# A change to a kernel

A Trainium2 kernel in Tile. Each change is traced through the code before it is run; then its result is given, and at the end why.

## The inputs

From the reference program:

~~~python
D_MODEL = 1024
BATCH = 1
SEQ = 512
DEPTH = 2
N_EVEN = (DEPTH + 1) // 2
N_ODD = DEPTH // 2
GLA_HEADS = 4
GLA_DK = 64
GLA_DV = 128
GLA_GATE_RANK = 16
GLA_GATE_TAU = 16.0
GLA_CHUNK = 64
DSA_HEADS = 4
DSA_HEAD_DIM = 128
IDX_HEADS = 8
IDX_DIM = 64
DSA_TOPK = 256
POOL_WINDOWS = (2, 4, 8, 16)
POOL_GROUPS = 4
POOL_CH = 128
SB_HEADS = 4
SB_HEAD_DIM = 128
BLOCK_Q = 128
ROPE_THETA = 10000.0
NORM_EPS = 1e-6
D_FF = ((8 * D_MODEL + 3 * 256 - 1) // (3 * 256)) * 256
AB_SPLITS = (GLA_HEADS * GLA_DK, GLA_HEADS * GLA_DK, GLA_HEADS * GLA_DV, GLA_GATE_RANK,
             GLA_HEADS * GLA_DV,
             DSA_HEADS * DSA_HEAD_DIM, DSA_HEADS * DSA_HEAD_DIM, DSA_HEADS * DSA_HEAD_DIM,
             IDX_HEADS * IDX_DIM, IDX_DIM, IDX_HEADS)
AB_IN = sum(AB_SPLITS)
D_MIX_AB = GLA_HEADS * GLA_DV + DSA_HEADS * DSA_HEAD_DIM
CD_SPLITS = (POOL_GROUPS * POOL_CH, SB_HEADS * SB_HEAD_DIM, SB_HEADS * SB_HEAD_DIM,
             SB_HEADS * SB_HEAD_DIM)
~~~

The reference program's inputs, by name, type and shape:

~~~text
x: float32 [1, 512, 1024]
c: float32 [1, 1024]
positions: int32 [1, 512]
ada_w: float32 [2, 1024, 6144]
ada_b: float32 [2, 6144]
mix_norm: float32 [2, 1024]
ffn_norm: float32 [2, 1024]
ffn_w1: float32 [2, 1024, 5632]
ffn_w2: float32 [2, 2816, 1024]
ab_w_in: float32 [1, 1024, 3672]
gla_gate_up: float32 [1, 16, 256]
gla_gate_b: float32 [1, 256]
gla_out_norm: float32 [1, 128]
dsa_q_norm: float32 [1, 128]
dsa_k_norm: float32 [1, 128]
ab_w_out: float32 [1, 1024, 1024]
cd_w_in: float32 [1, 1024, 2048]
pool_w: float32 [1, 4, 128, 128]
pool_scale: float32 [1, 512]
sb_q_norm: float32 [1, 128]
sb_k_norm: float32 [1, 128]
cd_w_out: float32 [1, 1024, 1024]
~~~

## The kernel

This version passes the check below. Parts that the changes do not touch are left out, as marked.

~~~python
import math
import numpy as np
import concourse.bass as bass
import concourse.tile as tile
from concourse import mybir
from concourse._compat import with_exitstack
F32 = mybir.dt.float32
F32R = mybir.dt.float32r
BF16 = mybir.dt.bfloat16
I32 = mybir.dt.int32
AF = mybir.ActivationFunctionType
ALU = mybir.AluOpType
PSUM = bass.MemoryType.PSUM
P = 128
T = 512
D = 1024
KD = D // P
NTB = T // P
FF = 2816
# ... lines 20 to 28 left out
def _consts():
    parts = []
    def add(name, a):
        a = np.broadcast_to(np.asarray(a, np.float32), (P, np.asarray(a).shape[-1]))
        KC[name] = (sum(q.shape[1] for q in parts), a.shape[1])
        parts.append(a)
    i = np.arange(P)
    add("ident", np.eye(P))
    add("ones", np.ones((P, P)))
    half = 10000.0 ** (-(np.arange(64) / 64))
    add("frow", half[None, :])
    q = 10000.0 ** (-(np.arange(32) / 32))
    col = q[i % 32] * np.where(i % 64 < 32, -1.0, 1.0)
    add("fcol", col[:, None])
    add("halfpi", np.full((1, 1), math.pi / 2))
    add("addmask", np.where(i[None, :] <= i[:, None], 0.0, NEG))
    add("topmask", np.where(i[None, :] <= i[:, None], 0.0, FLOOR))
    gm = ((i[:, None] <= i[None, :]) & (i[:, None] // 64 == i[None, :] // 64)).astype(np.float32)
    add("gmask", np.concatenate([gm, gm], axis=1))
    add("strict", (i[:, None] < i[None, :]).astype(np.float32))
    add("tri", (i[:, None] >= i[None, :]).astype(np.float32))
    add("sel", np.stack([i < 64, i >= 64], axis=1))
    t = np.arange(16)
    add("icnt", np.concatenate([1.0 / np.minimum(t + 1.0, w) for w in (2, 4, 8, 16)])[None, :])
    return np.ascontiguousarray(np.concatenate(parts, axis=1).astype(np.float32))
_KC = _consts()
# ... lines 55 to 61 stand in the diff
    G = nc.gpsimd
    mm = nc.tensor.matmul
    const = ctx.enter_context(tc.tile_pool(name="const", bufs=1))
    rawp = ctx.enter_context(tc.tile_pool(name="rawp", bufs=2))
    adap = ctx.enter_context(tc.tile_pool(name="adap", bufs=2))
    wp = ctx.enter_context(tc.tile_pool(name="wp", bufs=4))
    hp = ctx.enter_context(tc.tile_pool(name="hp", bufs=4))
    gatep = ctx.enter_context(tc.tile_pool(name="gatep", bufs=1))
    heap = ctx.enter_context(tc.tile_pool(name="heap", bufs=HEAP))
    tiny = ctx.enter_context(tc.tile_pool(name="tiny", bufs=8))
    pp = ctx.enter_context(tc.tile_pool(name="pp", bufs=8, space=PSUM))
    ET = mybir.EngineType
    MANUAL = {ET.PE, ET.Activation, ET.DVE, ET.Pool}
    ctx.enter_context(tc.manual_schedule(engines={ET.PE}))
    uid = [0]
    def nm(s):
        uid[0] += 1
        return f"{s}_{uid[0]}"
    def slot(dt=F32, w=512, name="s"):
        return heap.tile([P, w], dt, tag="s", name=nm(name))
    def bank(name="b"):
        return pp.tile([P, 512], F32, tag="b", name=nm(name))
    def small(w=1, name="t"):
        return tiny.tile([P, w], F32, tag=f"t{w}", name=nm(name))
    def ada_tile():
        return adap.tile([P, 1024], F32, tag="ada", name=nm("ada"))
    def raw_tile():
        return rawp.tile([P, 2048], F32, tag="raw", name=nm("raw"))
    def whl(w=1024):
        return (wp.tile([P, w], F32R, tag="whi", name=nm("whi")),
                wp.tile([P, w], F32R, tag="wlo", name=nm("wlo")))
    lo_eng = [nc.vector]
    def split(hi, lo, src):
        act(hi, src, AF.Copy)
        lo_eng[0].tensor_tensor(lo, src, hi, op=ALU.subtract)
    def mm3(ps, ah, al, bh, bl, first, last):
        mm(ps, ah, bh, start=first, stop=False)
        mm(ps, ah, bl, start=False, stop=False)
        mm(ps, al, bh, start=False, stop=last)
    def mm3_late(ps, ops):
        n = len(ops)
        for i, (ah, al, bh, bl, w_is_a) in enumerate(ops):
            mm(ps, ah, bh, start=i == 0, stop=False)
            mm(ps, *((ah, bl) if w_is_a else (al, bh)), start=False, stop=False)
        for i, (ah, al, bh, bl, w_is_a) in enumerate(ops):
            mm(ps, *((al, bh) if w_is_a else (ah, bl)), start=False, stop=i == n - 1)
# ... lines 108 to 111 left out
    kt = const.tile([P, kc.shape[1]], F32, name="kt")
    K0 = 2 * P + 66
    nc.scalar.dma_start(kt[:, 0:K0], kc[:, 0:K0])
    prmT = const.tile([P, P + 9], F32, name="prmT")
    nc.scalar.dma_start(prmT, prm)
    prm2T = prmT[:, P:P + 9]
    def K(name):
        o, w = KC[name]
        return kt[:, o:o + w]
    ident = K("ident")
    ones = K("ones")
# ... lines 123 to 125 left out
    G.memset(nhalf, -0.5)
    act(cond, craw, AF.Silu)
    condz = const.tile([P, 8, 32], F32, name="condz")
    G.memset(condz, 0.0)
    V.tensor_copy(condz[:, :, 0:1], cond.unsqueeze(2))
    craw2 = const.tile([P, 16], F32, name="craw2")
    for r in (0, 64):
        nc.gpsimd.dma_start(craw2[r:r + 64], c[0].rearrange("(p j) -> p j", j=16))
    act(cond2, craw2, AF.Silu)
    xh = [[None, None] for _ in range(NTB)]
    def load_x(eng):
        for tb in range(NTB):
            for n in range(2):
                xh[tb][n] = slot(name="x")
                eng.dma_start(xh[tb][n], x[0, tb * P:(tb + 1) * P, n * 512:(n + 1) * 512])
# ... lines 141 to 149 stand in the diff
    MAGIC = 12582912.0
    LIM = 3.1415925
    def sincos(ang, sin_out, cos_out, shape3=None):
        w = ang.shape[-1]
        k = slot(w=w, name="rk")
        V.tensor_scalar(k, ang, 1.0 / (2 * math.pi), MAGIC, ALU.mult, ALU.add)
        yield
        V.tensor_scalar(k, k, -MAGIC, None, ALU.add)
        yield
        for cc in (C1, C2, C3):
            V.scalar_tensor_tensor(ang, k, -cc, ang, ALU.mult, ALU.add)
            yield
        V.tensor_scalar(ang, ang, LIM, -LIM, ALU.min, ALU.max)
        act(sin_out, ang, AF.Sin)
        act(k, ang, AF.Abs)
        act(cos_out, k, AF.Sin, bias=K("halfpi"), scale=-1.0)
        yield
    def ada_mm(ps, rows, j0, j1):
        for j in range(j0, j1):
            g = j % 4
            mm(ps[32 * g:32 * g + 32, :], condz[:, j, :], rows[j], start=j < 4, stop=j >= 4)
    def ada_strip(l, s, acc2, lag):
        src = ada_w[l].rearrange("(p j) n -> p j n", j=8)
        for n in range(2):
            acc = slot(name="acc")
            for q in range(2):
                c0 = s * D + n * 512 + q * 256
                rows = []
                for h in range(2):
                    rt = ada_tile().rearrange("p (j n) -> p j n", j=4)
                    tc.keep_in_program_order(nc.sync.dma_start(rt, src[:, 4 * h:4 * h + 4, c0:c0 + 256]))
                    rows += [rt[:, j] for j in range(4)]
                for _ in range(lag):
                    yield
                ps = bank("ad")
                ada_mm(ps[:, 0:256], rows, 0, 8)
                act(acc[:, q * 256:(q + 1) * 256], ps[:, 0:256], AF.Copy)
            acc2.append(acc)
    def ada_cols(l, s, acc2):
        ps = bank("ac")
        for k in range(8):
            mm(ps[:, k:k + 1], acc2[k // 4][:, (k % 4) * P:(k % 4 + 1) * P], ones[:, 0:1],
               start=True, stop=True)
        V.tensor_tensor(adaT[:, l, s * 8:s * 8 + 8], ps[:, 0:8],
                        prmT[:, l * 48 + s * 8:l * 48 + s * 8 + 8], op=ALU.add)
    def ada_amul(l, which):
        V.scalar_tensor_tensor(amul[:, l, which, :], adaT[:, l, 8 + 24 * which:16 + 24 * which], 1.0,
                               prmT[:, 96 + 16 * which + l * 8:104 + 16 * which + l * 8],
                               ALU.add, ALU.mult)
    def ada_mm(ps, rows, j0, j1):
        for j in range(j0, j1):
            g = j % 4
            mm(ps[32 * g:32 * g + 32, :], condz[:, j, :], rows[j], start=j < 4, stop=j >= 4)
    def ada_strip(l, s, acc2, lag):
        src = ada_w[l].rearrange("(p j) n -> p j n", j=8)
        for n in range(2):
            acc = slot(name="acc")
            for q in range(2):
                c0 = s * D + n * 512 + q * 256
                rows = []
                for h in range(2):
                    rt = ada_tile().rearrange("p (j n) -> p j n", j=4)
                    tc.keep_in_program_order(nc.sync.dma_start(rt, src[:, 4 * h:4 * h + 4, c0:c0 + 256]))
                    rows += [rt[:, j] for j in range(4)]
                for _ in range(lag):
                    yield
                ps = bank("ad")
                ada_mm(ps[:, 0:256], rows, 0, 8)
                act(acc[:, q * 256:(q + 1) * 256], ps[:, 0:256], AF.Copy)
            acc2.append(acc)
    def ada_cols(l, s, acc2):
        ps = bank("ac")
        for k in range(8):
            mm(ps[:, k:k + 1], acc2[k // 4][:, (k % 4) * P:(k % 4 + 1) * P], ones[:, 0:1],
               start=True, stop=True)
        V.tensor_tensor(adaT[:, l, s * 8:s * 8 + 8], ps[:, 0:8],
                        prmT[:, l * 48 + s * 8:l * 48 + s * 8 + 8], op=ALU.add)
    def ada_amul(l, which):
        V.scalar_tensor_tensor(amul[:, l, which, :], adaT[:, l, 8 + 24 * which:16 + 24 * which], 1.0,
                               prmT[:, 96 + 16 * which + l * 8:104 + 16 * which + l * 8],
# ... lines 230 to 237 left out
    def ada_vec(l, s, acc2):
        src = ada_w[l].rearrange("(p j) n -> p j n", j=8)
        for n in range(2):
            c0 = s * D + n * 512
            st = {}
            def begin(c0=c0, st=st):
                st["acc"], st["b"] = slot(name="acc"), slot(name="abrow")
                nc.scalar.dma_start(st["b"][0:1], ada_b[l:l + 1, c0:c0 + 512])
            def load(rt, j, c0=c0):
                tc.keep_in_program_order(nc.sync.dma_start(rt, src[:, j, c0:c0 + 512]))
            def end(st=st):
                acc, b = st["acc"], st["b"]
                V.tensor_tensor(acc[0:1], acc[0:1], b[0:1], op=ALU.add)
                hi, lo = slot(F32R, name="acchi"), slot(F32R, name="acclo")
                V.tensor_copy(hi, acc)
                V.tensor_tensor(lo, acc, hi, op=ALU.subtract)
# ... lines 254 to 256 left out
    def ada_pair(l, s0, acc2):
        src = ada_w[l].rearrange("(p j) n -> p j n", j=16)
        for n in range(2):
            st = {}
            def begin(st=st):
                st["acc"] = slot(name="acc")
                acc2.append(st["acc"])
            def load(rt, j, n=n):
                for v in range(2):
                    c0 = (s0 + v) * D + n * 512
                    tc.keep_in_program_order(nc.sync.dma_start(rt[64 * v:64 * v + 64], src[:, j, c0:c0 + 512]))
            for j in range(16):
                yield j, 16, cond2, st, begin, load, lambda: None
    def ada_stream(rows, ahead=8, per=2):
        rows = list(rows)
        tiles = []
        def fetch(i):
            if i < len(rows):
                tiles.append(slot(name="ar"))
                rows[i][5](tiles[i], rows[i][0])
# ... lines 277 to 280 left out
        for i, (j, nj, cnd, st, begin, _, end) in enumerate(rows):
            if j == 0:
                begin()
                V.tensor_scalar(st["acc"], tiles[i], cnd[:, 0:1], None, ALU.mult)
            else:
                V.scalar_tensor_tensor(st["acc"], tiles[i], cnd[:, j:j + 1], st["acc"], ALU.mult, ALU.add)
# ... lines 287 to 291 left out
    def pair_fin(l, s0, acc2):
        ps = bank("ac")
        for k in range(8):
            mm(ps[:, 2 * k:2 * k + 2], acc2[k // 4][:, (k % 4) * P:(k % 4 + 1) * P], K("sel"),
               start=True, stop=True)
        at = slice(s0 * 8, s0 * 8 + 16)
        V.tensor_tensor(adaT[:, l, at].rearrange("p (v k) -> p k v", v=2),
                        ps[:, 0:16].rearrange("p (k v) -> p k v", v=2),
                        prmT[:, l * 48 + s0 * 8:l * 48 + s0 * 8 + 16].rearrange("p (v k) -> p k v", v=2),
# ... lines 301 to 306 left out
    def gate_bcast(acc2):
        g = gatep.tile([P, D], F32, tag="g", name=nm("gate"))
        for n in range(2):
            ps = bank("gb")
            for i in range(2):
                mm(ps, onesr, acc2[n][i], start=i == 0, stop=i == 1)
            act(g[:, n * 512:(n + 1) * 512], ps, AF.Copy)
        return g
    def rstd(dst, src, n, inv):
        G.tensor_scalar(dst, src, inv, EPS, ALU.mult, ALU.add)
        G.tensor_tensor(dst, dst, nhalf[:, 0:n], op=ALU.pow)
    def norm_tb(tb):
        ss = small(2, "ss")
        for n in range(2):
            junk = slot(BF16, name="junk")
            act(junk, xh[tb][n], AF.Square, accum_out=ss[:, n:n + 1])
        r = small(1, "r")
        G.tensor_tensor(r, ss[:, 0:1], ss[:, 1:2], op=ALU.add)
        rstd(r, r, 1, 1.0 / D)
        xn = [slot(name="xn"), slot(name="xn")]
        for n in range(2):
            V.tensor_scalar(xn[n], xh[tb][n], r, None, ALU.mult)
        return xn
    class H:
        pass
    def new_h():
        h = H()
        h.hi = [hp.tile([P, 2, T], F32R, tag="hhi", name=nm("hhi")) for _ in range(4)]
        h.lo = [hp.tile([P, 2, T], F32R, tag="hlo", name=nm("hlo")) for _ in range(4)]
        h.f = {}
        return h
    def h_k(h, l, which, xns, k, t0, hi_act):
        w = P * len(xns)
        tp = bank("tp")
        for i, xn in enumerate(xns):
            nc.tensor.transpose(tp[:, i * P:(i + 1) * P], xn[k // 4][:, (k % 4) * P:(k % 4 + 1) * P], ident)
        if which:
            if k % 2 == 0:
                h.f[k // 2, t0 // 256] = slot(name="hf").rearrange("p (k t) -> p k t", k=2)
            h32 = h.f[k // 2, t0 // 256][:, k % 2]
        else:
            h32 = slot(w=w, name="h32")
        act(h32, tp[:, 0:w], AF.Identity, scale=amul[:, l, which, k:k + 1],
            bias=adaT[:, l, which * 24 + k:which * 24 + k + 1])
        hi = h.hi[k // 2][:, k % 2, t0:t0 + w]
        lo = h.lo[k // 2][:, k % 2, t0:t0 + w]
        if hi_act:
            act(hi, h32, AF.Copy)
        else:
            V.tensor_copy(hi, h32)
        V.tensor_tensor(lo, h32, hi, op=ALU.subtract)
    def hT(h, k, a, b):
        return h.hi[k // 2][:, k % 2, a:b], h.lo[k // 2][:, k % 2, a:b]
    def load_cols(w, c0, n):
        rt = raw_tile()
        r3 = rt[:, 0:8 * n].rearrange("p (k n) -> p k n", k=8)
        nc.sync.dma_start(r3, w.rearrange("(k p) n -> p k n", p=P)[:, :, c0:c0 + n])
        return r3
    def cols_tile(r3, j):
        hi, lo = whl()
# ... lines 367 to 370 left out
    def load_rows(w, k0, nk, c0, n):
        rt = raw_tile()
        r3 = rt[:, 0:nk * n].rearrange("p (k n) -> p k n", k=nk)
        nc.sync.dma_start(r3, w[k0 * P:(k0 + nk) * P, c0:c0 + n].rearrange("(k p) n -> p k n", p=P))
        return r3
    def f1(ps, w3, h, a, b, M=P, late=False):
        if late:
            mm3_late(ps, [(w3[0][:, k, 0:M], w3[1][:, k, 0:M]) + hT(h, k, a, b) + (True,) for k in range(KD)])
            return
        for k in range(KD):
            hh, hl = hT(h, k, a, b)
            mm3(ps, w3[0][:, k, 0:M], w3[1][:, k, 0:M], hh, hl, k == 0, k == KD - 1)
    def f1_pair(w, c0, h):
        r3 = load_cols(w, c0, 256)
        res = []
        for j in range(2):
            w3 = cols_tile(r3, j)
            ps = bank("f1")
# ... lines 389 to 391 left out
    def f2_weights(w, c0):
        ws = []
        for q in range(2):
            r3 = load_rows(w, 4 * q, 4, c0, 512)
            for j in range(2):
                hi, lo = whl()
# ... lines 398 to 401 left out
    def f2_mm(ps, ws, h, tb, k0, k1):
        for k in range(k0, k1):
            hh, hl = hT(h, k, tb * P, (tb + 1) * P)
            hi, lo = ws[k // 2]
            s = slice((k % 2) * 512, (k % 2 + 1) * 512)
            mm3(ps, hh, hl, hi[:, s], lo[:, s], k == 0, k == KD - 1)
    def f2(w, c0, h, done):
        ws = f2_weights(w, c0)
        for half in range(2):
            tbs = (2 * half, 2 * half + 1)
            pss = [bank("f2") for _ in tbs]
# ... lines 413 to 419 left out
    class Pend:
# ... lines 421 to 428 left out
        def over(self, g):
            for _ in g:
# ... lines 431 to 435 left out
        V.tensor_tensor(xh[tb][n], xh[tb][n], tmp, op=ALU.add)
    def out_weights(w, half):
        ws = []
        for q in range(2):
            r3 = load_rows(w, 4 * half + 2 * q, 2, 0, D)
            for j in range(2):
                hi, lo = whl()
# ... lines 443 to 445 left out
    def out_mm(ws, mix, tb, n):
        ps = bank("op")
        for k in range(4):
            s = slice(n * 512, (n + 1) * 512)
# ... lines 450 to 452 left out
    class Mix:
# ... lines 454 to 460 left out
        def at(self, k, tb):
            i, j = (tb, k) if self.by_tb else (k, tb)
            return tuple(q[:, j * P:(j + 1) * P] for q in self.t[i])
    def run(main, *sides, keep=()):
        live = [iter(g) for g in sides]
        for _ in main:
            live = [g for g in live if next(g, "end") != "end"]
            for g in keep:
                next(g, None)
        while live:
            live = [g for g in live if next(g, "end") != "end"]
    def delay(g, n):
        for _ in range(n):
            yield
        yield from g
    def times(g, n):
        g = iter(g)
        while True:
            for _ in range(n):
                if next(g, "end") == "end":
                    return
            yield
    def chain(*gens):
        for g in gens:
            yield from g
    w_ab = ab_w_in[0]
    h0 = new_h()
# ... lines 488 to 581 stand in the diff
    posf = const.tile([P, NTB], F32, name="posf")
    cs = slot(name="cs")
    angk = slot(w=256, name="angk")
    def rot_gen():
        V.tensor_copy(angT, posr)
        yield
        V.tensor_scalar(angT, angT, K("fcol"), None, ALU.mult)
        yield
        yield from sincos(angT, sinT, cosT)
        V.tensor_copy(posf, posi)
        V.tensor_tensor(angk.rearrange("p (t f) -> p t f", f=64),
                        posf.unsqueeze(2).to_broadcast([P, NTB, 64]),
# ... lines 594 to 635 stand in the diff
    sm = slot(name="sm")
    ikr = slot(name="ikr")
    ikh, ikl = slot(F32R, name="ikh"), slot(F32R, name="ikl")
    iqr = []
    iw = const.tile([P, NTB, 8], F32, name="iw")
    gE = []
    gdec = []
    def iq_rope(i):
        t, sq = slot(name="iqr"), slot(name="sw")
        for b in range(2):
            act(sq[b * 32:(b + 1) * 32], acc_ps[i][(b ^ 1) * 32:((b ^ 1) + 1) * 32], AF.Copy)
        for b in range(2, 4):
            o = slice((b ^ 1) * 32, ((b ^ 1) + 1) * 32)
            V.scalar_tensor_tensor(sq[b * 32:(b + 1) * 32], acc_ps[i][o], -1.0, sinT[o], ALU.mult, ALU.mult)
        V.tensor_tensor(sq[0:64], sq[0:64], sinT[0:64], op=ALU.mult)
        V.tensor_tensor(t, acc_ps[i], cosT, op=ALU.mult)
        V.tensor_tensor(t, t, sq, op=ALU.add)
        iqr.append(t)
    iqs = []
    def iq_split(i):
        t = iqr[i]
        for e in range(2):
            a, b = slice(64 * e, 64 * e + 64), slice(64 - 64 * e, 128 - 64 * e)
            s2 = slot(F32R, name="iqs")
            act(s2[a], t[a], AF.Copy)
            V.tensor_tensor(s2[b], t[a], s2[a], op=ALU.subtract)
            iqs.append(s2)
    def small_stuff():
        act(sm[0:112], acc_ps[4][0:112], AF.Copy)
        sw = slot(name="sw")
        act(sw[0:32], acc_ps[4][32:64], AF.Copy)
        V.tensor_copy(sw[32:64], acc_ps[4][0:32])
# ... lines 668 to 673 left out
        iwp = bank("iw")
        for tb in range(NTB):
            nc.tensor.transpose(iwp[:, tb * 8:tb * 8 + 8], sm[64:72, tb * P:(tb + 1) * P], ident[64:72, 64:72])
        V.tensor_scalar(iw.rearrange("p t e -> p (t e)"), iwp[:, 0:32], (8 ** -0.5) * (64 ** -0.5), None, ALU.mult)
        for r in (0, 64):
            act(ikh[r:r + 64], ikr[0:64], AF.Copy)
        for r in (0, 64):
            V.tensor_tensor(ikl[r:r + 64], ikr[0:64], ikh[0:64], op=ALU.subtract)
# ... lines 682 to 688 left out
        for p in range(2):
            pre.append(bank("pre"))
            mm(pre[p], gup[96:112, p * P:(p + 1) * P], sm[96:112, :], start=True, stop=True)
        for p in range(2):
            ga.append(slot(name="ga"))
            act(ga[p], pre[p], AF.Abs, bias=prm2T[:, p:p + 1])
            gm.append(slot(name="gm"))
            V.tensor_scalar(gm[p], pre[p], prm2T[:, p:p + 1], 0.0, ALU.add, ALU.min)
        for p in range(2):
            act(ga[p], ga[p], AF.Exp, scale=-1.0)
        for p in range(2):
            act(ga[p], ga[p], AF.Ln, bias=1.0)
        for p in range(2):
            V.tensor_tensor(gm[p], gm[p], ga[p], op=ALU.subtract)
            gB.append(slot(name="gB"))
            V.tensor_tensor_scan(gB[p], rmask, gm[p], 0.0, ALU.mult, ALU.add)
        for p in range(2):
# ... lines 706 to 708 left out
            V.tensor_tensor(d1[p].rearrange("p (n c) -> p n c", c=64), B3,
                            B3[:, :, 31:32].to_broadcast([P, 8, 64]), op=ALU.subtract)
            V.tensor_tensor(d3[p].rearrange("p (n c) -> p n c", c=64),
                            B3[:, :, 63:64].to_broadcast([P, 8, 64]), B3, op=ALU.subtract)
# ... lines 713 to 715 left out
        for p in range(2):
            e2 = slot(name="ge2")
            dec = const.tile([P, 8], F32, name=nm("gdec"))
            act(e2, d1[p], AF.Exp, scale=-1.0 / 16)
            act(d1[p], d1[p], AF.Exp, scale=1.0 / 16)
            act(d3[p], d3[p], AF.Exp, scale=1.0 / 16)
            act(dec, gB[p].rearrange("p (n c) -> p n c", c=64)[:, :, 63], AF.Exp, scale=1.0 / 16)
            act(gB[p], gB[p], AF.Exp, scale=1.0 / 16)
# ... lines 724 to 731 left out
    def topk():
        for tb in (1, 2, 3):
            n = P * (tb + 1)
            acc = slot(w=n, name="isc")
            for hh in range(8):
                ps = bank("is")
                qs = iqs[hh][:, tb * P:(tb + 1) * P]
                mm(ps[:, 0:n], qs, ikh[:, 0:n], start=True, stop=False)
                mm(ps[:, 0:n], qs, ikl[:, 0:n], start=False, stop=True)
                rl = slot(w=n, name="rl")
                act(rl, ps[:, 0:n], AF.Relu)
                if hh == 0:
                    V.tensor_scalar(acc, rl, iw[:, tb, 0:1], None, ALU.mult)
                else:
                    V.scalar_tensor_tensor(acc, rl, iw[:, tb, hh:hh + 1], acc, ALU.mult, ALU.add)
                if hh % 4 == 3:
                    yield
            V.tensor_tensor(acc[:, tb * P:n], acc[:, tb * P:n], K("topmask"), op=ALU.add)
            iscore.append(acc)
    def select():
        rounds = [(tb, r) for r in range(16) for tb in (3, 2, 1)]
        for i, (tb, r) in enumerate(rounds):
            acc = iscore[tb - 1]
            m8 = small(8, "m8")
            V.max(m8, acc)
            V.match_replace(acc, m8, acc, TAKEN)
            if r == 15:
                V.tensor_scalar(acc, acc, TAKEN_TH, NEG, ALU.is_gt, ALU.mult)
# ... lines 760 to 763 left out
    def in_gla():
        kps = []
        for ps in f1_pair(w_ab, 256, h0):
            t = slot(name="gk")
            act(t, ps, AF.Copy)
            kps.append(t)
            yield
        gq["v"] = [slot(name="gv") for _ in range(NTB)]
        yield from f2(w_ab, 512, h0, lambda tb, ps: act(gq["v"][tb], ps, AF.Copy))
        for p, ps in enumerate(kps):
# ... lines 774 to 778 left out
        for p, ps in enumerate(f1_pair(w_ab, 0, h0)):
# ... lines 780 to 785 left out
        gq["sgr"] = [slot(name="sgr") for _ in range(NTB)]
        yield from f2(w_ab, 1040, h0, lambda tb, ps: act(gq["sgr"][tb], ps, AF.Silu))
    dq = {}
    def rot_tables(norm):
        wr = slot(w=P, name="wr")
        nc.scalar.dma_start(wr, norm[0].partition_broadcast(P))
        Cx, Sx = slot(name="Cx"), slot(name="Sx")
        C4 = Cx.rearrange("p (t j f) -> p t j f", t=NTB, j=2)
        S4 = Sx.rearrange("p (t j f) -> p t j f", t=NTB, j=2)
        cos3 = cs[:, 0:256].rearrange("p (t f) -> p t f", f=64)
        sin3 = cs[:, 256:512].rearrange("p (t f) -> p t f", f=64)
        for j in range(2):
            wj = wr[:, j * 64:(j + 1) * 64].unsqueeze(1).to_broadcast([P, NTB, 64])
            wo = wr[:, (1 - j) * 64:(2 - j) * 64].unsqueeze(1).to_broadcast([P, NTB, 64])
# ... lines 800 to 805 left out
    def head_rstd(raw, dst):
        ss = small(4, "hss")
        for hh in range(4):
            junk = slot(BF16, w=P, name="junk")
            act(junk, raw[:, hh * P:(hh + 1) * P], AF.Square, accum_out=ss[:, hh:hh + 1])
        rstd(dst, ss, 4, 1.0 / P)
    def qk_rope(tabs, is_q, outs, pend):
        Cx, Sx = tabs
        def done(tb, ps):
            rw = slot(name="qraw")
            act(rw, ps, AF.Copy)
            r = small(4, "qr")
# ... lines 818 to 830 left out
            if is_q:
                ns = const.tile([P, 8], F32, name=nm("qsc"))
# ... lines 833 to 835 left out
            else:
                for hh in range(4):
                    act(a3[:, hh], a3[:, hh], AF.Copy, scale=r[:, hh:hh + 1])
            pend.add(lambda: transpose4(a, outs, tb, None))
        return done
    def transpose4(a, outs, tb, scale):
        tp = bank("tp")
        for hh in range(4):
            nc.tensor.transpose(tp[:, hh * P:(hh + 1) * P], a[:, hh * P:(hh + 1) * P], ident)
        kw = {} if scale is None else {"scale": scale}
        if outs[0] == "tb":
            act(outs[1][tb], tp, AF.Copy, **kw)
        else:
            for hh in range(4):
                act(outs[1][hh][:, tb * P:(tb + 1) * P], tp[:, hh * P:(hh + 1) * P], AF.Copy, **kw)
    def in_dsa():
        dq["q"] = [slot(name="dqT") for _ in range(4)]
        dq["k"] = [slot(name="dkT") for _ in range(4)]
        dq["v"] = [slot(name="dv") for _ in range(NTB)]
        pend = Pend(3)
        yield from f2(w_ab, 2064, h0, qk_rope(rot_tables(dsa_k_norm), False, ("head", dq["k"]), pend))
        yield from pend.over(f2(w_ab, 1552, h0, qk_rope(rot_tables(dsa_q_norm), True, ("tb", dq["q"]), pend)))
        yield from pend.over(f2(w_ab, 2576, h0, lambda tb, ps: act(dq["v"][tb], ps, AF.Copy)))
# ... lines 859 to 861 left out
    def gla_state():
# ... lines 863 to 868 left out
        for t2 in range(2):
            tp = bank("tp")
            for i in range(2):
                for p in range(2):
                    tb = 2 * t2 + i
                    nc.tensor.transpose(tp[:, i * 256 + p * P:i * 256 + (p + 1) * P],
# ... lines 875 to 877 left out
        gst.append(slot(name="gst").rearrange("p (c q n) -> p c q n", c=2, q=2))
        for tb in range(NTB):
# ... lines 880 to 905 left out
    def gla_out():
# ... lines 907 to 916 left out
        def sB(tb):
            y = slot(name="gy")
            ss = small(4, "gss")
# ... lines 920 to 937 left out
            for hh in range(4):
                ob = obs[hh % 2][:, hh // 2 * P:(hh // 2 + 1) * P]
                junk = slot(BF16, w=P, name="junk")
# ... lines 941 to 948 left out
        def sC(tb):
            y = ys.pop(tb)
            tp = bank("tp")
# ... lines 952 to 966 left out
    def dsa():
        units = [(tb, hh) for tb in range(NTB) for hh in range(4)]
        stt = {}
        def s1(u):
# ... lines 971 to 976 left out
            V.tensor_tensor_reduce(out=t, in0=lg[:, 0:n], in1=addm[tb][:, 0:n], op0=ALU.add, op1=ALU.max,
                                   scale=1.0, scalar=-3.4e38, accum_out=mx)
# ... lines 979 to 987 left out
        def s2(u):
# ... lines 989 to 991 left out
            tp = bank("tp")
# ... lines 993 to 1020 left out
    for s_ in (2, 3, 4):
# ... lines 1022 to 1037 left out
        ps = bank("gb")
        mm(ps, ones, ada0[2][n], start=True, stop=True)
# ... lines 1040 to 1042 left out
        for tb in range(NTB):
# ... lines 1044 to 1049 left out
    for i, _ in enumerate(ds_):
# ... lines 1051 to 1055 left out
    for _ in ad:
        pass
    for _ in op:
# ... lines 1059 to 1062 left out
        for tb in range(3):
# ... lines 1064 to 1080 left out
        for _ in it:
# ... lines 1082 to 1101 left out
    NP = 4
    NQ = (NF - NP) // 2
    def ffn(l, h, g, side2=(), last=False, nxt=None):
# ... lines 1105 to 1113 left out
        acc = [[None, None] for _ in range(NTB)]
# ... lines 1115 to 1121 left out
        def kt(i):
# ... lines 1123 to 1148 left out
        def t_split(name, src, j, dst=None):
# ... lines 1150 to 1176 left out
        raw = {}
        def q_load(n):
            c0 = (FF if n % 2 else 0) + (NP + n // 2 * 2) * P
# ... lines 1180 to 1189 left out
        def prep(s):
# ... lines 1191 to 1201 left out
            if st == 1:
                prep.y = [slot(name="s2").rearrange("p (k n) -> p k n", k=4) for _ in range(2)]
                for p in range(2):
                    c_ = slice(p * P, (p + 1) * P)
# ... lines 1206 to 1212 left out
            if st in (2, 6):
                for p in range(2):
                    c_ = slice(p * P, (p + 1) * P)
# ... lines 1216 to 1229 left out
        def step_mm(s):
# ... lines 1231 to 1234 left out
            for p in range(2):
                ps = cur[bk][:, p * 256:(p + 1) * 256]
                c_ = slice(p * P, (p + 1) * P)
# ... lines 1238 to 1243 left out
        def keep(name, src, fn=AF.Copy):
# ... lines 1245 to 1249 left out
        def post(s):
            q, st = divmod(s, 7)
            i = NP + 2 * q
            a, b, c_ = cur["a"], cur.get("b"), cur.get("c")
# ... lines 1254 to 1316 left out
        for i in range(NF - NT_ + 2, NF):
            kts.append(kt(i))
# ... lines 1319 to 1321 left out
        for tb in range(NTB):
            for n in range(2):
# ... lines 1324 to 1328 left out
                if tb == 0:
                    y = slot(name="y")
                    act(y, acc[tb][n], AF.Copy)
                    acc[tb][n] = y
# ... lines 1333 to 1335 left out
                for m in range(2) if tb == 0 else (n,):
                    residual(tb, m, acc[tb][m], g)
                    if last:
                        nc.sync.dma_start(out[0, tb * P:(tb + 1) * P, m * 512:(m + 1) * 512], xh[tb][m])
            if tb < 2 and not last:
                xa.append(norm_tb(tb))
# ... lines 1342 to 1344 left out
    h1 = boundary(out_weights(ab_w_out[0], 1), mixB, g, 0, 1, ffn_first(0))
    ada1 = {s_: [] for s_ in range(2, 6)}
    ada0[5], adap0 = [], []
    side0 = ada_stream(chain(ada_vec(0, 5, ada0[5]), ada_pair(1, 0, adap0), ada_vec(1, 2, ada1[2])))
    def cd_first(h):
        ws = f2_weights(cd_w_in[0], 512)
        pss = [bank("f2") for _ in range(NTB)]
        ops = [[hT(h, k, tb * P, (tb + 1) * P)
                + tuple(q[:, (k % 2) * 512:(k % 2 + 1) * 512] for q in ws[k // 2]) + (False,)
                for k in range(KD)] for tb in range(2)]
        for kk in range(4):
            for tb in range(2):
                for k in (2 * kk, 2 * kk + 1):
                    hh, hl, whi, wlo, _ = ops[tb][k]
                    mm(pss[tb], hh, whi, start=k == 0, stop=False)
                    mm(pss[tb], hl, whi, start=False, stop=False)
            if kk % 2:
                yield
        for kk in range(4):
            for tb in range(2):
                for k in (2 * kk, 2 * kk + 1):
                    hh, hl, whi, wlo, _ = ops[tb][k]
                    mm(pss[tb], hh, wlo, start=False, stop=k == KD - 1)
            if kk % 2:
                yield
        for tb in range(2, 4):
# ... lines 1371 to 1378 left out
    w_cd = cd_w_in[0]
    sb = {}
    def transpose_split(a, outs, tb, sc):
        tp = bank("tp")
        for hh in range(4):
            nc.tensor.transpose(tp[:, hh * P:(hh + 1) * P], a[:, hh * P:(hh + 1) * P], ident)
        if outs[0] == "tb":
            dst = [(outs[1][tb][0], outs[1][tb][1], tp)]
        else:
            dst = [tuple(t[:, tb * P:(tb + 1) * P] for t in outs[1][hh]) + (tp[:, hh * P:(hh + 1) * P],)
                   for hh in range(4)]
        for hi, lo, src in dst:
            act(hi, src, AF.Copy, scale=sc)
        for hi, lo, src in dst:
            V.scalar_tensor_tensor(lo, src, sc, hi, ALU.mult, ALU.subtract)
    def sb_norm(outs, scale_col, extra, pend):
        sc = const.tile([P, 1], F32, name=nm("sbsc"))
        V.tensor_scalar(sc, prm2T[:, scale_col:scale_col + 1], extra, None, ALU.mult)
        def done(tb, ps):
            rw = slot(name="sraw")
            act(rw, ps, AF.Copy)
            r = small(4, "sr")
# ... lines 1401 to 1405 left out
    def in_cd():
        sb["q"] = [(slot(F32R, name="sqhi"), slot(F32R, name="sqlo")) for _ in range(4)]
        sb["k"] = [(slot(F32R, name="skhi"), slot(F32R, name="sklo")) for _ in range(4)]
        pend = Pend(3)
        qd = sb_norm(("head", sb["q"]), 7, 1.0, pend)
        for tb in range(NTB):
# ... lines 1412 to 1414 left out
        sb["v"] = [slot(name="sv") for _ in range(NTB)]
        yield from pend.over(f2(w_cd, 1536, h2, lambda tb, ps: act(sb["v"][tb], ps, AF.Copy)))
# ... lines 1417 to 1430 left out
    def sbatt():
        zz = {}
        def stA(hh):
# ... lines 1434 to 1436 left out
            for u, js in enumerate(UN):
                z = bank("z")
# ... lines 1439 to 1444 left out
            for u, w in enumerate(UW):
# ... lines 1446 to 1449 left out
            for u in range(3):
                act(sa[u], sa[u], AF.Exp, scale=-1.0)
            for u in range(3):
                act(sa[u], sa[u], AF.Ln, bias=1.0)
# ... lines 1454 to 1460 left out
            for u in range(3):
                act(hi[u], sa[u], AF.Copy)
            for u in range(3):
                V.tensor_tensor(lo[u], sa[u], hi[u], op=ALU.subtract)
            zz[hh] = (zs, hi, lo)
        def stB(hh):
            zs, hi, lo = zz[hh]
            pss = []
            for u, js in enumerate(UN):
                ps = bank("sn")
                for j, o in js[::-1]:
# ... lines 1472 to 1478 left out
                    for i, (lt, r, c0) in enumerate(ops):
                        mm(ps[:, c0:o + n], lt, r, start=i == 0, stop=i == len(ops) - 1)
                pss.append(ps)
            for u, w in enumerate(UW):
                V.tensor_tensor(zs[u], zs[u], pss[u][:, 0:w], op=ALU.subtract)
# ... lines 1484 to 1489 left out
        def stC(hh):
            zs, _, _ = zz.pop(hh)
            o = bank("so")
            for j in range(4):
                u, c0 = where[j]
                mm(o[:, j * P:T], sb["v"][j][:, hh * P:(hh + 1) * P], zs[u][:, c0:c0 + T - j * P],
                   start=j == 0, stop=j == 3)
            hi, lo = mixD.put(hh)
            act(hi, o, AF.Copy)
            V.tensor_tensor(lo, o, hi, op=ALU.subtract)
# ... lines 1500 to 1503 left out
    def pool_mix(pend):
        pw = slot(name="pw")
        nc.scalar.dma_start(pw.rearrange("p (g d) -> p g d", g=4), pool_w[0].rearrange("g c d -> c g d"))
        gi = 0
        for c0 in (0, 256):
            for ps in f1_pair(w_cd, c0, h2):
                u = slot(name="pu")
                act(u, ps, AF.Copy)
                s = u
                sft = 1
                for _ in range(gi + 1):
# ... lines 1515 to 1521 left out
                V.scalar_tensor_tensor(po, s, 1.0 / w, u, ALU.mult, ALU.subtract)
                t16 = small(16, "t16")
                V.tensor_tensor(t16, s[:, 0:16], K("icnt")[:, gi * 16:gi * 16 + 16], op=ALU.mult)
                V.tensor_tensor(po[:, 0:16], t16, u[:, 0:16], op=ALU.subtract)
# ... lines 1526 to 1528 left out
    def pool_out(gi, po, pw):
        ps = bank("py")
        mm(ps, pw[:, gi * P:(gi + 1) * P], po, start=True, stop=True)
        sc = prm2T[:, 3 + gi:4 + gi]
        hi, lo = mixC.put(gi)
        act(hi, ps, AF.Copy, scale=sc)
        V.scalar_tensor_tensor(lo, ps, sc, hi, ALU.mult, ALU.subtract)
# ... lines 1536 to 1540 left out
    def l1_main():
        yield from in_cd()
        yield from outproj_first(cd_w_out[0], 0, mixC, gl["g1"])
    lo_eng[0] = nc.gpsimd
    ad = chain(*(ada_strip(1, s_, ada1[s_], 1) for s_ in (3, 4)))
    run(l1_main(), fin1(), delay(sbatt(), 6), keep=(ad,))
    for _ in ad:
        pass
    for s_ in (3, 4):
        ada_fin(1, s_, ada1[s_])
    lo_eng[0] = nc.vector
    h3 = boundary(out_weights(cd_w_out[0], 1), mixD, gl["g1"], 1, 1, ffn_first(1))
    ffn(1, h3, lambda: gate_bcast(ada1[5]), ada_stream(ada_vec(1, 5, ada1[5])), last=True)
_INS = ["x", "c", "positions", "ada_w", "ada_b", "ffn_w1", "ffn_w2", "ab_w_in", "gla_gate_up",
        "dsa_q_norm", "dsa_k_norm", "ab_w_out", "cd_w_in", "pool_w", "cd_w_out"]
_PRM = ["ada_b", "mix_norm", "ffn_norm", "gla_gate_b", "gla_out_norm", "pool_scale", "sb_q_norm", "sb_k_norm"]
def _arrays(inputs):
# ... lines 1558 to 1564 stand in the diff
    import concourse.bacc as _bacc
    from concourse.bass_utils import run_bass_kernel_spmd
    nc = _bacc.Bacc("TRN2", target_bir_lowering=False, num_devices=1)
    arrays, aps = {}, []
    for name, a in _arrays(inputs).items():
        arrays[f"in_{name}_dram"] = a
        aps.append(nc.dram_tensor(f"in_{name}_dram", a.shape, mybir.dt.from_np(a.dtype),
                                  kind="ExternalInput").ap())
    out = nc.dram_tensor("out_0_dram", (1, T, D), F32, kind="ExternalOutput").ap()
    with tile.TileContext(nc) as tc:
        trunk(tc, *aps, out)
    r = run_bass_kernel_spmd(nc, [arrays], core_ids=[0])
    return r.results[0]["out_0_dram"]
~~~

## The check

Each version is built for the chip and then run in the instruction-level simulator with its race detector on. The run must end, and the outputs must be finite and agree with the reference within bounds. A version can fail by a data race, a semaphore race, a deadlock, NaN or inf, wrong values, a read of memory that it has not written, or a refusal by the build. The simulator fills memory that was never written with NaN and refuses most reads of bytes that still belong to an earlier tile. Tile gives a tile its slot at its first write; tiles of one tag take their slots in the order in which the code first writes them, while other ready work may be reordered; a deadlock over slots is found when the kernel is built. The race detector takes semaphore waits and drains, with what follows from them, as order. Queue order serves between TensorE's matmuls and transposes, except in the row-tile case below; on another engine it does not order a compute instruction's write after an earlier compute instruction's read, whatever the distance. It also counts as data races, when nothing orders them, two engines on one PSUM bank and 32-partition quadrant, reads included; two matmuls from different row tiles of one tiling mode into one bank and quadrant; and two Pool instructions in which different Q7 cores both read or both write the same 16 partitions, the cores being counted from each operand's start partition. A wait on an engine's compute instruction covers its earlier compute instructions. Most reads of SBUF or PSUM bytes last written under another tensor's name are refused, padding included.

## Change 1, to the kernel above

~~~diff
--- before.py
+++ after.py
@@ -55,7 +55,7 @@
 _KA = ("ident", "ones", "addmask", "topmask", "gmask", "strict", "tri")
 @with_exitstack
 def trunk(ctx, tc, x, c, positions, ada_w, ada_b, ffn_w1, ffn_w2, ab_w_in, gla_gate_up,
-          dsa_q_norm, dsa_k_norm, ab_w_out, cd_w_in, pool_w, cd_w_out, prm, w0, kc, out):
+          dsa_q_norm, dsa_k_norm, ab_w_out, cd_w_in, pool_w, cd_w_out, prm, w0a, w0b, kc, out):
     nc = tc.nc
     act = nc.scalar.activation
     V = nc.vector
@@ -141,9 +141,6 @@
     posi = const.tile([P, NTB], I32, name="posi")
     posr = slot(I32, name="posr")
     gup = const.tile([P, 256], F32, name="gup")
-    nc.scalar.dma_start(posi, positions[0].rearrange("(t p) -> p t", p=P))
-    nc.scalar.dma_start(posr, positions[0].partition_broadcast(P))
-    nc.scalar.dma_start(gup[96:112], gla_gate_up[0])
     adaT = const.tile([P, 2, 48], F32, name="adaT")
     amul = const.tile([P, 2, 2, 8], F32, name="amul")
     C1, C2, C3 = 6.25, 17.0 / 512.0, -1.7817820414e-5
@@ -488,94 +485,107 @@
     man = tc.manual_schedule(engines=MANUAL | {ET.SP})
     man.__enter__()
     rows = {}
-    ws0 = [None] * KD
-    def st_ada(s_, n):
-        src = ada_w[0].rearrange("(p j) n -> p j n", j=8)
-        c0 = s_ * D + n * 512
-        rows[s_, n] = []
-        for q in range(2):
-            if n == 0 or (s_, q) == (0, 1):
-                for j in range(4 * q, 4 * q + 4):
-                    r_ = slot(name="ar")
-                    nc.sync.dma_start(r_, src[:, j, c0:c0 + 512])
-                    rows[s_, n].append(r_)
-            else:
-                w = 4 if s_ else 2
-                for j in range(4 * q, 4 * q + 4, w):
-                    t = (raw_tile() if s_ else ada_tile()).rearrange("p (j n) -> p j n", j=w)
-                    nc.sync.dma_start(t, src[:, j:j + w, c0:c0 + 512])
-                    rows[s_, n] += [t[:, i] for i in range(w)]
+    src0 = ada_w[0].rearrange("(p j) n -> p j n", j=8)
+    def st_ada(s_, c_, tiles):
+        c0 = s_ * D + c_ * 256
+        w = 8 // len(tiles)
+        rows[s_, c_] = []
+        for i, t in enumerate(tiles):
+            t = t.rearrange("p (j n) -> p j n", j=w)
+            nc.sync.dma_start(t, src0[:, i * w:(i + 1) * w, c0:c0 + 256])
+            rows[s_, c_] += [t[:, j] for j in range(w)]
+    def slots4():
+        return [slot(name="ar") for _ in range(4)]
+    wa = [None] * KD
     def st_w(k):
-        wt = slot(name="w0a"), slot(w=112, name="w0b")
-        nc.sync.dma_start(wt[0], w0[k * P:(k + 1) * P, 0:512])
-        nc.sync.dma_start(wt[1], w0[k * P:(k + 1) * P, 512:624])
-        ws0[k] = wt
-    load_x(nc.sync)
-    st_ada(1, 0)
-    st_ada(0, 0)
-    for k in range(4):
-        st_w(k)
-    st_ada(1, 1)
-    st_ada(0, 1)
-    for k in range(4, 8):
-        st_w(k)
+        wa[k] = slot(name="w0a")
+        nc.sync.dma_start(wa[k], w0a[k * P:(k + 1) * P])
+    x0 = []
+    for tb in range(NTB):
+        x0.append(wp.tile([P, D], F32, tag=("whi", "wlo")[tb % 2], name=nm("x0")))
+        nc.sync.dma_start(x0[tb], x[0, tb * P:(tb + 1) * P])
+    wb = gatep.tile([P, D], F32, tag="g", name=nm("w0b"))
+    for c_ in range(4):
+        for s_ in (1, 0):
+            st_ada(s_, c_, slots4() if c_ == 3 or (c_, s_) == (1, 0) else
+                   [ada_tile() for _ in range(2)] if c_ == 1 else [raw_tile()])
+        if c_ == 0:
+            nc.sync.dma_start(wb[:, 0:896], w0b)
+        for k in (2 * c_, 2 * c_ + 1):
+            st_w(k)
+        if c_ == 1:
+            nc.sync.dma_start(posi, positions[0].rearrange("(t p) -> p t", p=P))
+            nc.sync.dma_start(posr, positions[0].partition_broadcast(P))
+            nc.sync.dma_start(gup[96:112], gla_gate_up[0])
     nc.sync.dma_start(kt[:, K0:], kc[:, K0:])
     wbank = bank("wm")
     def warm(n):
         for _ in range(n):
             mm(wbank, idle[:, 0:P], idle, start=True, stop=True)
-    def st_row(s_, n):
+    def st_strips(c_):
         ps = bank("ad")
-        ada_mm(ps, rows[s_, n], 0, 8)
+        for i, s_ in enumerate((1, 0)):
+            ada_mm(ps[:, i * 256:(i + 1) * 256], rows[s_, c_], 0, 8)
         acc = slot(name="acc")
         act(acc, ps, AF.Copy)
         return acc
-    def st_cols(n, accs):
+    def st_cols(c_, acc):
         ps = bank("adac")
-        for k in range(4):
-            for s_ in range(2):
-                mm(ps[:, s_ * 4 + k:s_ * 4 + k + 1], accs[s_][:, k * P:(k + 1) * P], ones[:, 0:1],
-                   start=True, stop=True)
-        ks = slice(4 * n, 4 * n + 4)
-        V.tensor_tensor(adaT[:, 0, 0:16].rearrange("p (s k) -> p s k", s=2)[:, :, ks],
-                        ps[:, 0:8].rearrange("p (s k) -> p s k", s=2),
-                        prmT[:, 0:16].rearrange("p (s k) -> p s k", s=2)[:, :, ks], op=ALU.add)
-        V.scalar_tensor_tensor(amul[:, 0, 0, ks], adaT[:, 0, 8 + 4 * n:12 + 4 * n], 1.0,
-                               prmT[:, 96 + 4 * n:100 + 4 * n], ALU.add, ALU.mult)
+        for i in range(4):
+            mm(ps[:, i:i + 1], acc[:, i * P:(i + 1) * P], ones[:, 0:1], start=True, stop=True)
+        ks = slice(2 * c_, 2 * c_ + 2)
+        for i, s_ in enumerate((1, 0)):
+            o = slice(8 * s_ + 2 * c_, 8 * s_ + 2 * c_ + 2)
+            V.tensor_tensor(adaT[:, 0, o], ps[:, 2 * i:2 * i + 2], prmT[:, o], op=ALU.add)
+        V.scalar_tensor_tensor(amul[:, 0, 0, ks], adaT[:, 0, 8 + 2 * c_:10 + 2 * c_], 1.0,
+                               prmT[:, 96 + 2 * c_:98 + 2 * c_], ALU.add, ALU.mult)
+    def st_norm(tb):
+        ss, r = small(1, "ss"), small(1, "r")
+        act(slot(BF16, w=D, name="junk"), x0[tb], AF.Square, accum_out=ss)
+        rstd(r, ss, 1, 1.0 / D)
+        xn = [slot(name="xn"), slot(name="xn")]
+        for n in range(2):
+            V.tensor_scalar(xn[n], x0[tb][:, n * 512:(n + 1) * 512], r, None, ALU.mult)
+        return xn
     def st_tp1(tp, k, tb):
         nc.tensor.transpose(tp[:, tb * P:(tb + 1) * P], xn0[tb][k // 4][:, (k % 4) * P:(k % 4 + 1) * P], ident)
     def st_tp(k):
-        tp = bank("tp")
+        tps[k] = bank("tp")
         for tb in range(NTB):
-            st_tp1(tp, k, tb)
-        return tp
-    def st_h(k, tp):
+            st_tp1(tps[k], k, tb)
+    def st_h(k):
         h32 = slot(name="h32")
-        act(h32, tp, AF.Identity, scale=amul[:, 0, 0, k:k + 1], bias=adaT[:, 0, k:k + 1])
+        act(h32, tps[k], AF.Identity, scale=amul[:, 0, 0, k:k + 1], bias=adaT[:, 0, k:k + 1])
         hh, hl = hT(h0, k, 0, T)
         V.tensor_copy(hh, h32)
         V.tensor_tensor(hl, h32, hh, op=ALU.subtract)
+    wsp = {}
+    def st_wb_split():
+        hi, lo = whl()
+        act(hi[:, 0:896], wb[:, 0:896], AF.Copy)
+        V.tensor_tensor(lo[:, 0:896], wb[:, 0:896], hi[:, 0:896], op=ALU.subtract)
+        wsp["b"] = hi, lo
     def st_w_split(k):
-        wa, wb = ws0[k]
-        whi, wlo = whl()
-        act(whi[:, 0:512], wa, AF.Copy)
-        act(whi[:, 512:624], wb, AF.Copy)
-        V.tensor_tensor(wlo[:, 0:512], wa, whi[:, 0:512], op=ALU.subtract)
-        V.tensor_tensor(wlo[:, 512:624], wb, whi[:, 512:624], op=ALU.subtract)
-        return whi, wlo
+        if k % 2 == 0:
+            wsp["a"] = whl()
+        hi, lo = (q[:, (k % 2) * 512:(k % 2 + 1) * 512] for q in wsp["a"])
+        act(hi, wa[k], AF.Copy)
+        V.tensor_tensor(lo, wa[k], hi, op=ALU.subtract)
+        wsp[k] = hi, lo
     acc_ps = []
-    def st_mm(k, w):
-        whi, wlo = w
+    def st_mm(k):
         if not acc_ps:
             acc_ps.extend(bank("ko") for _ in range(5))
         hh, hl = hT(h0, k, 0, T)
-        tiles = [(acc_ps[i][0:112 if i == 4 else P], slice(i * P, 624 if i == 4 else (i + 1) * P))
-                 for i in (4, 0, 1, 2, 3)]
-        for ps, c in tiles:
-            mm(ps, whi[:, c], hh, start=k == 0, stop=False)
-            mm(ps, wlo[:, c], hh, start=False, stop=False)
-        for ps, c in tiles:
-            mm(ps, whi[:, c], hl, start=False, stop=k == KD - 1)
+        tiles = [(acc_ps[i], tuple(q[:, i * P:(i + 1) * P] for q in wsp[k])) for i in range(4)]
+        tiles.append((acc_ps[4][0:112], tuple(q[:, k * 112:(k + 1) * 112] for q in wsp["b"])))
+        for ps, (wh, _) in tiles:
+            mm(ps, wh, hh, start=k == 0, stop=False)
+        yield
+        for ps, (_, wl) in tiles:
+            mm(ps, wl, hh, start=False, stop=False)
+        for ps, (wh, _) in tiles:
+            mm(ps, wh, hl, start=False, stop=k == KD - 1)
     cosT = slot(name="cosT")
     sinT = slot(name="sinT")
     angT = slot(name="angT")
@@ -594,42 +604,45 @@
                         K("frow").unsqueeze(1).to_broadcast([P, NTB, 64]), op=ALU.mult)
         yield
         yield from sincos(angk, cs[:, 256:512], cs[:, 0:256])
-    warm(16)
-    xn0 = [norm_tb(tb) for tb in range(NTB)]
-    tps = [bank("tp") for _ in range(4)]
+    tps = {}
+    xn0 = [st_norm(tb) for tb in range(NTB)]
+    warm(14)
+    for k in range(4):
+        tps[k] = bank("tp")
     for tb in range(NTB):
         for k in range(4):
             st_tp1(tps[k], k, tb)
-    for _ in rot_gen():
+        warm(2)
+    acc = st_strips(0)
+    st_wb_split()
+    st_w_split(0)
+    st_w_split(1)
+    st_cols(0, acc)
+    warm(8)
+    st_h(0)
+    st_h(1)
+    rot = rot_gen()
+    for k in range(KD):
+        c_ = (k + 1) // 2
+        if k in (2, 4):
+            next(rot, None)
+            next(rot, None)
+        if k % 2 and c_ < 4:
+            acc = st_strips(c_)
+        for _ in st_mm(k):
+            if k % 2 and c_ < 4:
+                st_cols(c_, acc)
+                st_h(2 * c_)
+                st_w_split(2 * c_)
+                st_h(2 * c_ + 1)
+                st_w_split(2 * c_ + 1)
+        if k % 2 == 0 and 0 < k < 6:
+            st_tp(k + 2)
+            st_tp(k + 3)
+        for _ in range(2):
+            next(rot, None)
+    for _ in rot:
         pass
-    warm(6)
-    a1 = st_row(1, 0)
-    a0 = st_row(0, 0)
-    wsp = {0: st_w_split(0), 1: st_w_split(1)}
-    st_cols(0, (a0, a1))
-    warm(10)
-    for k in range(4):
-        st_h(k, tps[k])
-    for k in range(4):
-        wsp[k + 2] = st_w_split(k + 2) if k < 2 else None
-        if k == 3:
-            a1 = st_row(1, 1)
-            a0 = st_row(0, 1)
-        st_mm(k, wsp[k])
-    tps += [st_tp(4)]
-    st_cols(1, (a0, a1))
-    tps += [st_tp(5)]
-    wsp[4] = st_w_split(4)
-    st_h(4, tps[4])
-    wsp[5] = st_w_split(5)
-    for k in range(4, 8):
-        if k + 2 < 8:
-            tps.append(st_tp(k + 2))
-        if k + 1 < 8:
-            st_h(k + 1, tps[k + 1])
-        st_mm(k, wsp[k])
-        if k + 2 < 8:
-            wsp[k + 2] = st_w_split(k + 2)
     man.__exit__(None, None, None)
     onesr = const.tile([P, P], F32R, name="onesr")
     V.tensor_copy(onesr, ones)
@@ -1558,7 +1571,9 @@
     a = {n: np.ascontiguousarray(inputs[n]) for n in _INS}
     a["prm"] = np.ascontiguousarray(np.concatenate([inputs[n].reshape(-1, P) for n in _PRM]).T)
     w = inputs["ab_w_in"][0]
-    a["w0"] = np.ascontiguousarray(np.concatenate([w[:, 3088:3672], w[:, 1000:1040]], axis=1))
+    w0 = np.concatenate([w[:, 3088:3672], w[:, 1000:1040]], axis=1)
+    a["w0a"] = np.ascontiguousarray(w0[:, :512])
+    a["w0b"] = np.ascontiguousarray(w0[:, 512:].reshape(KD, P, 112).transpose(1, 0, 2).reshape(P, KD * 112))
     a["kc"] = _KC
     return a
 def kernel(**inputs):
~~~

### Trace

1. The diff, hunk by hunk.
- Signature: `w0` becomes `w0a`, `w0b`.
- The DMAs into `posi`, `posr`, `gup` leave the scalar queue and reappear on the sync queue at `c_ == 1`.
- Loads: `st_ada` works in 256-column strips into `s`, `ada` or `raw` tiles. `load_x(nc.sync)` is removed. `x0` goes into `wp` (tags `whi`, `wlo`, `bufs=4`), `wb` into `gatep` (tag `g`, `bufs=1`).
- Helpers: `st_strips` puts two strips in one PSUM bank; `st_cols`, `st_norm`, `st_wb_split` and `st_w_split` are new or reshaped; `st_mm` becomes a generator.
- Main sequence: a new interleave over `k`, PSUM tag `b` (`bufs=8`), inside `manual_schedule` for PE, ACT, DVE, Pool and SP.
- Host: `w0a` is [1024, 512], `w0b` is [128, 896].

2. Who fills `xh` now? It starts as `[[None, None] ...]`, and only `load_x` assigns it in the printed code. `norm_tb`, `residual` and the final store read it. `load_x` takes an engine as argument, which fits a second caller. Any such call stands in lines left out, so this point cannot be decided from the printed lines. `st_norm` reads `x0`, which its own DMAs write.

3. Shapes and indices. `w0` has 584 + 40 = 624 columns, so `w0[:, 512:]` has 112, and `w0b[p, k*112 + c]` is row `k*128 + p`. This matches `q[:, k * 112:(k + 1) * 112]`; for k = 7 the end is 896, the written extent of `wb` and of its split. `st_ada` with four slots has `w = 2`, 2 × 256 = 512 columns; two `ada` tiles give 4 × 256 = 1024; one `raw` tile gives 8 × 256 = 2048. In `st_cols`, `acc` holds s = 1 in columns 0:256 and s = 0 in 256:512, so `ps` columns 0,1 go to `adaT[:, 0, 8 + 2c_ ...]` and 2,3 to `adaT[:, 0, 2c_ ...]`. For `c_ = 3` these are 14:16 and 6:8, the chunks k = 6, 7. The indices agree.

4. Accumulation flags. The Trainium skill, page "PSUM — Partial Sum Buffer", states that a first matmul clears the written-bits of the whole bank on its quadrants but not the data. In `st_strips` the s = 1 group finishes j = 0..7 before the s = 0 group starts, so cleared bits meet no later accumulate into columns 0:256. In `st_mm` each tile has its own bank and only `start=k == 0` in the first pass opens it.

5. Slots of `whi` and `wlo`. `x0[0]`, `x0[2]` take two `whi` slots and `x0[1]`, `x0[3]` two `wlo` slots; `st_norm` releases them before any split. `wsp["b"]` holds one slot per tag until `st_mm(7)`. The pair for k = 2, 3 is written inside `st_mm(1)` while the pair for k = 0, 1 is live: three of four. The junk tile in `st_norm` is 1024 bf16 = 2048 bytes, the size of a 512 fp32 slot.

6. Slots of `raw` and `ada` on the SP queue. `c_ = 0` fills both `raw` slots. `(1, 1)` takes both `ada` slots and `(1, 0)` four `s` slots. `c_ = 2` waits for `st_strips(0)`, which needs only earlier DMAs and `condz`. `posi`, `posr` are issued before that wait, and `rot_gen` first runs at the end of k = 0. `kt[:, K0:]` comes last, but `fcol`, `frow` and `halfpi` lie below `K0` = 128 + 128 + 64 + 1 + 1 = 322. The `s` total cannot be formed, since `HEAP` is left out.

7. PSUM banks up to k = 0. `wbank` and `tps[0..3]` make five; `ad` and `adac` make seven and are released by their ACT and DVE readers. After `warm(8)` `wbank` is free, and `st_h(0)`, `st_h(1)` release `tps[0]`, `tps[1]`. At k = 0, `acc_ps` takes five banks, held to `stop=k == KD - 1` and beyond. With `tps[2]`, `tps[3]` that is seven.

8. k = 1, `c_ = 1`. `st_strips(1)` takes the eighth bank, and `act(acc, ps, AF.Copy)` releases it. `st_cols(1)` reuses it. `st_h(2)` and `st_h(3)` then release `tps[2]`, `tps[3]`, so five remain. No cycle here: the release of `ad` needs nothing later on PE.

9. k = 2 to 7. `k % 2 == 0 and 0 < k < 6` holds for k = 2 and 4. At k = 2, `st_tp(4)`, `st_tp(5)` make seven. At k = 3, `ad` then `adac` use the eighth, and `st_h(4)`, `st_h(5)` free two. At k = 4, `st_tp(6)`, `st_tp(7)` make seven; k = 5 (`c_ = 3`) repeats the pattern. At k = 7, `c_ = 4` fails `c_ < 4`. The peak is eight and never nine.

10. Writers before readers. `st_mm(2)` needs `wsp[2]` and h chunk 2, both traced in the yield of `st_mm(1)`; likewise 4, 5 in `st_mm(3)` and 6, 7 in `st_mm(5)`. `wsp["a"] = whl()` is rebound during `st_mm(1)`, but `tiles` was built from `wsp[1]` before the yield, so the later passes read the old pair. `amul[:, 0, 0, ks]` is written by `st_cols(c_)` ahead of `st_h(2 * c_)`.

11. Fixed queue order. In k = 1 PE runs the `st_cols` matmuls after waiting on the ACT copy, which precedes `st_h(2)` on ACT. DVE's `next(rot)` work waits on `posr`, whose DMA follows only `ada` and `s` loads. The `rot_gen` slots (`angT`, `cs`, `rk`) are now first written after the `w0a` and `ar` slots of later strips in trace order, since tag `s` is written in code order: the `c_ = 3` `ar` slots and `wa[6]`, `wa[7]` stand on SP behind the `raw` wait, which `st_strips(0)` clears. But the `xn` slots of `st_norm`, also tag `s`, are written in code after those `c_ = 3` slots.

12. Does that last order close a cycle? `xn` first writes follow the `c_ = 3` `ar` slots and `wa[4..7]`. Those DMAs stand on SP, in manual order, behind `st_ada(1, 2, [raw_tile()])`. That DMA needs a `raw` slot, released only by the `ada_mm` matmuls of `st_strips(0)`. On PE, in manual order, `st_strips(0)` stands after the `st_tp1(tps[k], k, tb)` loop, which reads `xn0`. The chain is: `xn` write after `ar` write, after the `raw` slot, after `st_strips(0)`, after `st_tp1`, after the `xn` write. This corrects step 6, which counted only data inputs. In the old code `st_ada(1, 1)` used two `raw` tiles and `(0, 1)` two `ada` tiles, so no load waited for a release. Whether the order within a tag holds one engine's first write behind another engine's blocked first write decides the matter; read strictly, the stated rule does, while a free slot in `heap` could otherwise serve `xn` at once. The Trainium skill does not say.

13. Weighing. Indices, flags and bank counts close. The first fault that can be met is the cycle of step 12: four `raw_tile()` loads against `bufs=2`, with the release behind transposes whose `s` inputs are written after the blocked loads. It follows from the stated order of first writes and would appear at build, before any value is computed. The missing `load_x` of step 2 ranks below it, being undecided. The forecast is a deadlock over slots found when the kernel is built.

Verdict before the run: it deadlocks (chance of passing: 42 in 100).

### Result

The version deadlocked.

~~~text
DeadlockException: Deadlock detected!
Tile raw_27_156 (needed by I-157, InstDMACopy from kernel.py::495) is waiting for a slot of tag 'raw' of pool 'rawp' (bufs=2); all of that tag's slots are held by raw_15_128, raw_16_130.
If the tiles on a line above must be live at the same time, raise bufs= for their tag or give some of them another tag.
  line 1589, in kernel: with tile.TileContext(nc) as tc:
~~~

## Trying a fix

Step 12 found this fault. In the message, `raw_27_156` is the first `raw_tile()` of `c_ = 2`, needed by the DMA I-157; `raw_15_128` and `raw_16_130` are the two of `c_ = 0`, which fill `bufs=2` until the blocked `st_strips(0)` has read them.

~~~diff
--- before.py
+++ after.py
@@ -506,5 +506,5 @@
         nc.sync.dma_start(x0[tb], x[0, tb * P:(tb + 1) * P])
     wb = gatep.tile([P, D], F32, tag="g", name=nm("w0b"))
-    for c_ in range(4):
+    def st_loads(c_):
         for s_ in (1, 0):
             st_ada(s_, c_, slots4() if c_ == 3 or (c_, s_) == (1, 0) else
@@ -518,5 +518,6 @@
             nc.sync.dma_start(posr, positions[0].partition_broadcast(P))
             nc.sync.dma_start(gup[96:112], gla_gate_up[0])
-    nc.sync.dma_start(kt[:, K0:], kc[:, K0:])
+    st_loads(0)
+    st_loads(1)
     wbank = bank("wm")
     def warm(n):
@@ -615,4 +616,7 @@
         warm(2)
     acc = st_strips(0)
+    st_loads(2)
+    st_loads(3)
+    nc.sync.dma_start(kt[:, K0:], kc[:, K0:])
     st_wb_split()
     st_w_split(0)
~~~

The `xn` and junk slots are now written in code before the `c_ = 2` loads, and `st_strips(0)` stands before them too, so each `raw` wait looks back only. The SP queue keeps its order. Tag `s` then holds about 30 tiles: 8 `xn`, 12 `ar`, 8 `w0a`, `posr`, `acc`; the older version held more at its start, so `HEAP` likely suffices. Later slot pressure or a race in left-out lines remains the risk. Chance of passing: 77 in 100.

The patched version passed the check.

The run confirms that, once `st_loads(2)` and `st_loads(3)` are traced after `st_strips(0)`, the check passes; it was not run on a chip. The patch cures the fault, with the same SP queue order and no part of the change undone. What it gives up is freedom in tag `s`: `wa[4]` and later tiles now come after `acc`. That `HEAP` suffices was a guess at a left-out line, which the pass bears out. Moving the `kt[:, K0:]` load was not tested alone.

## Why change 1 failed

The deciding rule is the check's: tiles of one tag are first written in code order. So a slot wait on SP can hold back the `xn` writes on DVE, though no data passes between them. Under `manual_schedule` neither SP nor PE may step past its blocked instruction, which closes the cycle. The message prints only the slot wait; the rest is recounted from the code.

Before the change the `load_x` and `ar` loads also preceded `xn`, but only two `raw` and two `ada` tiles were taken there, so no load waited for a `raw` or `ada` release.

On a chip. The build stops while the instructions are being ordered, so no program exists and nothing reaches a chip.

The trace in hindsight. The forecast was right, and step 12 decided it. Step 6 is false in "waits for `st_strips(0)`, which needs only earlier DMAs and `condz`": on PE it also follows the `st_tp1` loop, as step 12 corrected. Step 11's "which `st_strips(0)` clears" repeats that slip. Step 11 is also false in "follows only `ada` and `s` loads": on SP the `posr` DMA also follows the `x0` loads, the two `raw` loads of `c_ == 0` and the `wb` load, though neither of those `raw` loads has to wait for a release. Step 12's doubt on the order within tag `s` is settled for the strict reading by the check's rule, and the patched version, which traces the `xn` writes ahead of the `c_ == 2` loads, passes in keeping with it. Steps 2 and 6 rested on left-out lines (`xh`, `HEAP`). The patched version does not restore `load_x(nc.sync)`, so that was no fault; it also keeps the bank sequence of steps 7 to 9, peak eight.

To carry over. When loads are hoisted into one early loop under a manual schedule, count the tiles of each tag against `bufs`. For each load that must wait for a release, check that the releasing reader does not depend on a tile that comes, in its tag's order of first writes, after tiles written by instructions queued behind that load.
